# A change to a kernel

A Trainium2 kernel in raw Bass. Each change is traced through the code before it is run; then its result is given, and at the end why.

## The inputs

From the reference program:

~~~python
D_MODEL = 1024
BATCH = 1
SEQ = 256
DEPTH = 2
GRID_W = 64
CTX_LEN = 256
N_MIXERS = 2
EXPAND = 2
D_INNER = EXPAND * D_MODEL
HG_HEAD_DIM = 128
HG_HEADS = D_INNER // HG_HEAD_DIM
HG_CHUNK = 32
N_HG_LAYERS = (DEPTH + 1) // 2
MLA_NOPE_DIM = 128
MLA_ROPE_DIM = 64
MLA_V_DIM = 128
MLA_HEADS = D_INNER // MLA_V_DIM
MLA_Q_RANK = D_MODEL // 4
MLA_KV_RANK = D_MODEL // 8
MLA_SCALE = (MLA_NOPE_DIM + MLA_ROPE_DIM) ** -0.5
N_MLA_LAYERS = DEPTH // 2
ROPE_THETA = 10000.0
ROPE_AXIS_DIM = MLA_ROPE_DIM // 2
Q_BLOCK = 128
NORM_EPS = 1e-6
N_Q_HEADS = 8
N_KV_HEADS = 2
HEAD_DIM = 64
Q_PER_KV = N_Q_HEADS // N_KV_HEADS
ATTN_WIDTH = N_Q_HEADS * HEAD_DIM
KV_WIDTH = N_KV_HEADS * HEAD_DIM
WINDOW = 128
BLOCK = 128
ROPE_BASE = 10000.0
POOL_GROUPS = 4
POOL_GROUP_DIM = 64
POOL_WIDTH = POOL_GROUPS * POOL_GROUP_DIM
POOL_WINDOWS = (2, 4, 8, 16)
FOURIER_GROUPS = 4
FOURIER_GROUP_DIM = 64
FOURIER_WIDTH = FOURIER_GROUPS * FOURIER_GROUP_DIM
N_BRANCHES = 3
D_FF = 2816
def setup_inputs(seed=0):
    out = dict(first_inputs(seed))
    for name, value in second_inputs(seed + 1).items():
        if name != "x":
            out[name + "_2"] = value
    return out
def setup_inputs(seed=0):
    import zlib
    import numpy as np
    out = dict(_drawn_inputs(seed))
    spreads = {}
    factors = {'mla_qa_norm': 2.774,
     'ctx_2': 4.292,
     'norm_mix_2': 8.0,
     'norm_ffn_2': 8.0,
     'attn_sink_2': 8.0,
     'pool_scale_2': 8.0}
    for name, (base, spread) in spreads.items():
        noise = np.random.default_rng([zlib.crc32(name.encode()), seed]).standard_normal(out[name].shape)
        drawn = base * np.exp(spread * noise) if base else spread * noise
        out[name] = __import__('jax').numpy.asarray(drawn.astype(out[name].dtype))
    for name, factor in factors.items():
        out[name] = (out[name] * factor).astype(out[name].dtype)
    return out
~~~

## The kernel

This version passes the check below. Parts that the changes do not touch are left out, as marked.

~~~python
import concourse.bass as bass
from concourse import mybir
from contextlib import ExitStack, contextmanager
import numpy as np
D = 1024
KT = D // 128
CTX = 256
LAT = 256
T = CTX + LAT
NG = T // 128
EPS = 1e-6
HG_HEADS = 16
# ... lines 13 to 33 left out
class Steps:
    def __init__(self, eng, sem):
        self.eng, self.sem, self.n = eng, sem, 0
# ... lines 37 to 41 left out
    def link(self, ins):
        self.mark(ins)
        self.settle()
# ... lines 45 to 56 left out
class Ring:
# ... lines 58 to 62 left out
    def stage(self, name, slots, words, turns, parts, first_slot=0, at=0, total=None, turned=0, order=None):
# ... lines 64 to 66 left out
        for j in range(slots):
            lo, hi = at + j * words, at + (j + 1) * words
# ... lines 69 to 86 left out
    def fill(self, sp, name, copies, between=None):
# ... lines 88 to 117 left out
def build(nc, w, const, out):
    F32, I32 = mybir.dt.float32, mybir.dt.int32
    ALU, ACT, AX = mybir.AluOpType, mybir.ActivationFunctionType, mybir.AxisListType.X
    V, S, PE = nc.vector, nc.scalar, nc.tensor
    ctx = ExitStack()
    with ctx:
        def sb(name, words, dt=F32):
            return ctx.enter_context(nc.sbuf_tensor(name, [128, words], dt))[:, :]
        def sem(name):
            return ctx.enter_context(nc.semaphore(name))
        ps = ctx.enter_context(nc.psum_tensor("ps", [128, 8, 512], F32))[:, :, :]
# ... lines 129 to 131 left out
        xT = sb("xT", KT * T).rearrange("p (k t) -> p k t", k=KT)
        T_hg = xT.rearrange("p k t -> p (k t)").rearrange("p (s k t) -> p s k t", s=4, k=4)
        x_apart = nc.dram_tensor("x_apart", (128, KT * T), F32, kind="Internal").ap()
        hT = sb("hT", KT * T).rearrange("p (k t) -> p k t", k=KT)
        ring_mem = sb("ring_mem", Ring.WORDS)
        ident = sb("ident", 128)
        ones = sb("ones1024", 128)
        VEC = 520
        vecs = sb("vecs", VEC)
        COND, PRE, POST, MIX, FFN, FINAL, OG, QAG, KVG, PSC, ADAB, MODB, CONV = (
# ... lines 142 to 148 left out
        rstd = sb("rstd", T)
        root = sb("root", T)
# ... lines 151 to 161 left out
        at = Place()
# ... lines 163 to 165 left out
        at = Place()
# ... lines 167 to 187 left out
        at = Place()
# ... lines 189 to 206 left out
        at = Place()
# ... lines 208 to 230 left out
        poolm = at(2 * 4 * 256).rearrange("p (s g t) -> p s g t", s=2, g=4)
# ... lines 232 to 242 left out
        P1_mg = root
        up_free = pooled_at
        ctx2_in = view(pooled, (D, 2), (1, D))
        at = Place()
# ... lines 247 to 252 left out
        at = Place(up_free)
        S_up = at(2 * 4 * 512).rearrange("p (b s k n) -> p b s k n", b=2, s=4, k=4)
        T_up = at(3 * 4 * 256).rearrange("p (s k t) -> p s k t", s=3, k=4)
        U_up = at(3 * 256).rearrange("p (s t) -> p s t", s=3)
        P1_up = root
# ... lines 258 to 263 stand in the diff
        x_loaded, ctx2_loaded, vec_loaded, tab_loaded, msk_loaded = sem("x_loaded"), sem("ctx2_loaded"), sem("vec_loaded"), sem("tab_loaded"), sem("msk_loaded")
        dve_step, act_step, pool_step = sem("dve_step"), sem("act_step"), sem("pool_step")
        vec_turned, vec_ready, x_turned, x_copied = sem("vec_turned"), sem("vec_ready"), sem("x_turned"), sem("x_copied")
        rows_kept, mod_turned, coef_ready = sem("rows_kept"), sem("mod_turned"), sem("coef_ready")
# ... lines 268 to 273 left out
        squared, stat_summed, root_ready, normed, h_ready = (
            sem("squared"), sem("stat_summed"), sem("root_ready"), sem("normed"), sem("h_ready"))
# ... lines 276 to 282 left out
        y_kept, x_added, half_full = sem("y_kept"), sem("x_added"), sem("half_full")
# ... lines 284 to 297 left out
        mg_full, gates_ready, mg_read, y_ready, out_full = (
            sem("mg_full"), sem("gates_ready"), sem("mg_read"), sem("y_ready"), sem("out_full"))
# ... lines 300 to 302 left out
            sem("one_full"), sem("two_full"), sem("five_full"), sem("six_full"), sem("seven_full"))
        one_kept, two_kept, five_kept, seven_kept = sem("one_kept"), sem("two_kept"), sem("five_kept"), sem("seven_kept")
        s3_ready, s2_ready, s4_ready, t_ready, u_ready, whole_ready = (
# ... lines 306 to 311 stand in the diff
        ring.stage("hg_in", 5, 2048, PAIRS, [1] * 5)
        ring.stage("hg_out", 4, 2048, 2, [1] * 4)
        ring.stage("mla_a", 2, 2048, 1, [1, 2], first_slot=4, at=8192)
# ... lines 315 to 317 left out
        for l in range(2):
            ring.stage(f"in{l}", 5, 2048, 1, [1, 4, 4, 1, 1])
            ring.stage(f"merge{l}", 4, 2048, 4, [1, 1, 1, 4])
            ring.stage(f"out{l}", 4, 2048, 1, [1] * 4)
            ring.stage(f"up{l}", 4, 2048, 6, [2] * 4, first_slot=2, at=4096, total=FT, turned=2)
# ... lines 323 to 333 stand in the diff
            if name == "out":
# ... lines 335 to 344 stand in the diff
        def halves(l):
            n = T - CTX * l
            return [("_a", 0, n // 2), ("_b", n // 2, n)]
        h_base = {name: 8 * sum(p for _, p in HNORMS[:n]) for n, (name, _) in enumerate(HNORMS)}
        h_end = {name: h_base[name] + 8 * p for name, p in HNORMS}
        def norm_scalar(act, name, src, sq, n, between=lambda: None, at=0):
            k_n = dict(NORMS)[name]
            for k in range(k_n):
                S.activation(sq(k), src(k), ACT.Square).then_inc(squared, 1)
            between()
            if name in QUARTERED:
                act.wait_ge(quarters_summed, QUARTERED.index(name) + 1)
                act.wait_ge(normed, sq_base[name])
                S.activation(root[:, at:at + n], stat(name, n), ACT.Copy).then_inc(quarters_kept, 1)
            act.wait_ge(stat_summed, norm_no[name] + 1)
            if norm_no[name]:
                act.wait_ge(normed, sq_base[name])
            S.activation(root[:, at:at + n], stat(name, n), ACT.Sqrt, bias=eps, scale=32.0 if name in QUARTERED else 8.0 / k_n).then_inc(root_ready, 1)
        def quarters_tensor(pe, name, sq, n):
            pe.wait_ge(root_ready, norm_no[name])
            for k in range(8):
                pe.wait_ge(squared, sq_base[name] + k + 1)
                c = k % 4 * 32
                mm = PE.matmul(stat(name, n)[c:c + 32, :], ones[:, 0:32], sq(k), start=k < 4, stop=k >= 4)
            mm.then_inc(quarters_summed, 1)
        def whole_tensor(pe, name, n, at=0):
            pe.wait_ge(quarters_kept, QUARTERED.index(name) + 1)
            PE.matmul(stat(name, n), ones, root[:, at:at + n], start=True, stop=True).then_inc(stat_summed, 1)
        def norm_tensor(pe, name, sq, ones_, n):
            k_n = dict(NORMS)[name]
            if norm_no[name]:
                pe.wait_ge(root_ready, norm_no[name])
            for k in range(k_n):
                pe.wait_ge(squared, sq_base[name] + k + 1)
                mm = PE.matmul(stat(name, n), ones_, sq(k), start=k == 0, stop=k == k_n - 1)
            mm.then_inc(stat_summed, 1)
        def norm_vector(dve, st, name, n, at=0):
            dve.wait_ge(root_ready, norm_no[name] + 1)
            st.link(V.reciprocal(rstd[:, at:at + n], root[:, at:at + n]))
        def modulate_coef(st, scale, gain):
            V.scalar_tensor_tensor(coef, scale, 1.0, view(gain, (1, 8), (0, 2)), ALU.add, ALU.mult).then_inc(coef_ready, 1)
        def normed_vector(name, src, c0, c1, at=0):
            for k in range(8):
                V.tensor_tensor(hT[:, k, c0:c1], src(k), rstd[:, at:at + c1 - c0], ALU.mult).then_inc(normed, 1)
# ... lines 389 to 415 left out
        def mod_keep_scalar(act, number, bank, full, count):
# ... lines 417 to 419 left out
            S.activation(mod_rows, bank[:, 0:256], ACT.Copy).then_inc(rows_kept, 1)
# ... lines 421 to 425 left out
        def mod_add_vector(dve, number, bank, dst, group, bias):
            dve.wait_ge(mod_turned, number + 1)
            V.tensor_tensor(view(dst, (4, 4), (2, 2), (1, 2), at=group * 16), view(bank, (32, 4), (128, 2), (1, 2), at=256),
                            view(vecs, (2, 4), (1, 2), (0, 2), at=group * 8 + bias), ALU.add).then_inc(mod_ready, 1)
# ... lines 430 to 437 left out
        def modulate_scalar(act, name, shift, halves):
            act.wait_ge(coef_ready, coef_no[name] + 1)
            for k in range(8):
                act.wait_ge(normed, sq_base[name] + k + 1)
                for c in halves:
                    cols = slice(c * 256, c * 256 + 256)
                    S.activation(hT[:, k, cols], hT[:, k, cols], ACT.Identity, scale=coef[:, k, c:c + 1],
                                 bias=shift[:, k, c:c + 1]).then_inc(h_ready, 1)
        def modulate_part_scalar(act, name, part, shift, cols, c):
            act.wait_ge(coef_ready, coef_no[name] + 1)
            for k in range(8):
                act.wait_ge(normed, sq_base[name + part] + k + 1)
                S.activation(hT[:, k, cols], hT[:, k, cols], ACT.Identity, scale=coef[:, k, c:c + 1],
                             bias=shift[:, k, c:c + 1]).then_inc(h_ready, 1)
# ... lines 452 to 463 left out
        eps = sb("eps", 1)
# ... lines 465 to 480 left out
        def _(sp):
# ... lines 482 to 494 left out
            def mod_load(i, h):
                name, l, group = mod_tiles(i, h // 2)
                k0 = h % 2 * 4
                sp.dma_start(mod_mem, wk[name][l][:, k0:k0 + 4, bass.ds(group * MOD_COLS, MOD_COLS)]).then_inc(mod_loaded, 16)
# ... lines 499 to 503 left out
            sp.wait_ge(x_copied, KT)
            sp.dma_start(x_apart, xT.rearrange("p k t -> p (k t)")).then_inc(x_saved, 16)
# ... lines 506 to 530 left out
            sp.dma_start(xT.rearrange("p k t -> p (k t)"), x_apart).then_inc(x_back, 16)
# ... lines 532 to 553 left out
            def late_load(n):
# ... lines 555 to 558 left out
                elif n >= 3:
# ... lines 560 to 566 left out
            for l in range(2):
# ... lines 568 to 575 left out
                def merge(j, t):
                    if j < 3:
                        return [(strip(f"merge{l}", j, 8), wk["w_in_2"][l][:, :, bass.ds(t * 256 + (1280 + MG_ORDER[j] * 1024), 256)])]
                    s = strip(f"merge{l}", 3, 8)
                    cols = bass.ds(t * 256, 256)
# ... lines 581 to 584 left out
                ring.fill(sp, f"out{l}", lambda j, t: [(strip(f"out{l}", j, 8), wk["w_out_2"][l][:, :, j * 256:j * 256 + 256])])
                ring.fill(sp, f"up{l}", lambda j, f: [
                    (strip(f"up{l}", j, 8)[:, :, 0:128], wk["w_up_2"][l][:, :, f * 128:f * 128 + 128]),
# ... lines 588 to 593 stand in the diff
                sp.dma_start(out[0][g * 128:g * 128 + 128, :], o_out[:, g, :]).then_inc(out_stored, 16)
            sp.wait_ge(out_stored, 32)
        def wait_h(pe, name, k):
            pe.wait_ge(h_ready, h_base[name] + dict(HNORMS)[name] * (k + 1))
# ... lines 598 to 602 left out
        def ada_group_tensor(pe, t):
            for j in range(4):
# ... lines 605 to 616 left out
                elif j == 1:
# ... lines 618 to 1318 left out
                        ffn_norm_tensor(pe, l, "_a")
        def ffn_norm_tensor(pe, l, part):
            _, lo, hi = halves(l)["_a_b".index(part) // 2]
            pe.wait_ge(x_added, x_part(l, "out", part, 1 if part == "_a" else 7))
# ... lines 1323 to 1330 left out
        def up_tensor(pe, l):
# ... lines 1332 to 1339 left out
            def plain(f, between=lambda: None):
# ... lines 1341 to 1345 left out
                product(f, "P1", wj[:, 0:4, 0:128], hT[:, 0:4, a], (lambda k: wait_h(pe, f"ffn{l}_a", k)) if f == 0 else None)
                between()
                product(f, "P2", wj[:, 4:8, 0:128], hT[:, 4:8, a], (lambda k: wait_h(pe, f"ffn{l}_a", 4 + k)) if f == 0 else None)
            def third(f):
                pe.wait_ge(sums_ready, FT * l + f + 1)
                return product(f, "P3", S_up[:, f % 2, 3], hT[:, 4:8, b], (lambda k: wait_h(pe, f"ffn{l}_b", 4 + k)) if f == 0 else None)
# ... lines 1352 to 1378 left out
            ffn_norm_tensor(pe, l, "_b")
            for f in range(FT):
                if f == 0:
                    plain(1, lambda: whole_tensor(pe, f"ffn{l}_b", hw, at=hw))
                    pe.wait_ge(root_ready, norm_no[f"ffn{l}_b"] + 1)
# ... lines 1384 to 1388 left out
        def late_sum_tensor(pe, n):
# ... lines 1390 to 1393 left out
            if n >= 4:
                pe.wait_ge(x_added, x_part(0, "down", "_a", 3 if n == 4 else 7))
# ... lines 1396 to 1404 left out
        def down_tensor(pe, l):
            n = T - CTX * l
            name = f"down{l}"
            late_sums = {(0, 2, 0): 0, (0, 3, 6): 1, ("_a", 0, 6): 2, ("_a", 1, 20): 3, ("_a", 3, 12): 4, ("_b", 3, 4): 5} if l == 0 else {}
            late_turns = {(0, 2, 9): 0, (0, 3, 14): 1, ("_a", 0, 16): 2, ("_a", 2, 6): 3, ("_a", 3, 20): 4} if l == 0 else {}
# ... lines 1410 to 1426 left out
            for part, lo, hi in halves(l):
                for j in range(4):
                    ring.wait_loaded(pe, name, j, 1)
                    if part == "_b":
                        pe.wait_ge(x_added, x_part(l, "down", "_a", j))
                    if l == 0 and j == 3:
                        pe.wait_ge(mod_ready, LATE_FIRST + (4 if part == "_a" else 5))
# ... lines 1434 to 1441 stand in the diff
                        mm.then_inc(out_full, 1)
                        continue
                    strip_used(mm)
                    if j == 0:
                        pe.wait_ge(x_added, x_part(l, "down", "_a", 4))
# ... lines 1447 to 1461 stand in the diff
            pe.wait_ge(tab_loaded, 16)
            pe.wait_ge(x_loaded, 32)
            for k in range(KT):
                if k >= 4:
                    pe.wait_ge(x_copied, k - 3)
                for g in range(NG):
                    mm = PE.transpose(ps[:, k % 4, g * 128:g * 128 + 128], x_in[:, g, k * 128:k * 128 + 128], ident)
# ... lines 1469 to 1471 left out
            for n, rows in enumerate(VROWS):
                bank, col = (6, at_) if n < 5 else (4, 0)
                mm = PE.transpose(ps[:, bank, col:col + rows], v_in[n][0:rows, :], ident[0:rows, 0:rows])
                at_ += rows
            mm.then_inc(vec_turned, 1)
            norm_tensor(pe, "hg_pre", lambda k: hT[:, k, :], ones, T)
# ... lines 1478 to 1481 left out
            pe.wait_ge(x_copied, KT)
# ... lines 1483 to 1517 left out
            for idx, count in enumerate((4, 4, 4, 4, 4, 4, 4, 3, 6, EARLY)):
# ... lines 1519 to 1527 left out
            for l in range(2):
                n, c0 = T - CTX * l, CTX * l
                in_tensor(pe, l)
                attend_tensor(pe, l, lambda: spectra_tensor(pe, l))
                branches_tensor(pe, l)
                merge_tensor(pe, l)
# ... lines 1534 to 1541 stand in the diff
            m = idx % 2
            first_turn = isinstance(i, int) and i == 0
            if idx < 4:
# ... lines 1545 to 1549 left out
                S.activation(k_st[:, d, m * T:m * T + T], bank, ACT.Sigmoid, scale=-1.0).then_inc(act_freed, 1)
            elif idx < 8:
# ... lines 1552 to 1554 left out
            else:
                S.activation(v_st[:, 2 * m:2 * m + 2, :], bank, ACT.Copy).then_inc(act_freed, 1)
# ... lines 1557 to 1559 left out
        def hg_one_scalar(act, i, j):
# ... lines 1561 to 1565 left out
            S.activation(P1_hg, ps[:, 0, 0:256], ACT.Copy).then_inc(one_kept, 1)
        def hg_seven_scalar(act, i, j):
            act.wait_ge(seven_full, nth(i, j))
            S.activation(P57_hg[:, 256:512], ps[:, 1, 256:512], ACT.Copy).then_inc(seven_kept, 1)
        def hg_two_scalar(act, i, j):
# ... lines 1571 to 1576 left out
            S.activation(hg_part(j, 0, 256), ps[:, 0, 0:256], ACT.Copy).then_inc(two_kept, 1)
        def hg_five_scalar(act, i, j):
            act.wait_ge(five_full, nth(i, j))
            S.activation(P57_hg[:, 0:256], ps[:, 1, 0:256], ACT.Copy).then_inc(five_kept, 1)
        def hg_signed_scalar(act, i, j):
            act.wait_ge(whole_ready, nth(i, j))
            if j in (0, 3):
                S.activation(k_st[:, 1 - j // 3, :], hg_whole[j], ACT.Sigmoid, scale=-1.0).then_inc(act_freed, 1)
# ... lines 1585 to 1593 left out
        def hg_keys_scalar(act, i, term):
# ... lines 1595 to 1599 left out
            S.activation(view(K_c, (2 * h, PC // (2 * h)), (h, 2), (1, h)), comb(Kw, h), ACT.Copy).then_inc(kc_ready, 1)
# ... lines 1601 to 1604 left out
        def hg_turn_scalar(act, i):
            for n in range(4):
                act.wait_ge(kt_full, i * 4 + n + 1)
                d, half = divmod(n, 2)
                S.activation(kTw[:, d, half * 4:half * 4 + 4, :], ps[:, turned_banks(i)[n % 2], :], ACT.Copy).then_inc(kt_free, 1)
        def hg_square_scalar(act, i):
            for hd in range(2):
                act.wait_ge(o_full, raised(i * 2 + hd + 1))
                S.activation(o_sq[:, hd, :], ps[:, OB[hd], :], ACT.Square).then_inc(o_squared, 1)
        def hg_mean_scalar(act, i):
            for hd in range(2):
                act.wait_ge(ms_full, i * 2 + hd + 1)
                S.activation(hg_root[hd], ps[:, mean_banks(i)[hd], :], ACT.Sqrt, bias=eps, scale=8.0).then_inc(rt_ready, 1)
# ... lines 1618 to 1623 left out
        def hg_close_scalar(act):
            for j in range(4):
                wait_strip(act, "hg_out", j, 0)
                S.activation(hT[:, j, :], ps[:, YB[j], :], ACT.Copy).then_inc(y_kept, 1)
            for h in range(2):
# ... lines 1629 to 1631 left out
                for j in range(4):
# ... lines 1633 to 1636 left out
                    S.activation(hT[:, 4 + j, cols], ps[:, 4 - 4 * h + j, 0:256], ACT.Copy).then_inc(y_kept, 1)
                post_scalar(act, "hg_post" + part, [k + 1 + (4 * h if k >= 4 else 0) for k in range(8)], y_sq[:, :, cols], lo)
                def src(k):
                    act.wait_ge(x_added, 8 * h + k + 1)
# ... lines 1641 to 1643 left out
        def mla_close_scalar(act):
            def keep(t):
                for j in range(4):
                    wait_strip(act, "mla_out", j, t)
                    S.activation(hT[:, 4 * t + j, CTX:T], ps[:, 4 - 4 * t + j, 0:LAT], ACT.Copy).then_inc(y_kept, 1)
            keep(0)
            def ctx2(k):
                act.wait_ge(x_copied, KT + k // 2 + 1)
# ... lines 1652 to 1661 left out
        def mla_scalar(act):
# ... lines 1663 to 1701 left out
            def exps(u):
# ... lines 1703 to 1705 left out
                for hd in range(2):
                    ins = S.activation(Pm[:, u % 2, hd, :], ps[:, u % 2 * 2 + hd, :], ACT.Exp, scale=MLA_SCALE,
                                       bias=stm[:, u % 2, 1, hd:hd + 1], accum_out=stm[:, u % 2, 2, hd:hd + 1])
# ... lines 1709 to 1741 left out
        def attend_scalar(act, l):
            b = base(l)
            units = att_units(l)
            def exps(u):
# ... lines 1746 to 1750 left out
                for c in range(n):
                    h2, k0 = c * nk // T, c * nk % T
                    S.activation(sc[:, u % 2, h2, k0:k0 + nk], ps[:, att_banks(u) + h2, k0:k0 + nk], ACT.Exp, scale=ATT_SCALE,
                                 bias=stb[:, u % 2, 1, c:c + 1], accum_out=stb[:, u % 2, 3, c:c + 1])
# ... lines 1755 to 1772 left out
        def branches_scalar(act, l):
# ... lines 1774 to 1782 left out
            for gp in range(2):
                act.wait_ge(br_full, b["br"] + 6 + gp)
                S.activation(brT[:, 4 + gp, l * 256:T], ps[:, (3, 6)[gp], l * 256:T], ACT.Identity,
                             scale=vecs[:, PSC + 2 * l + gp:PSC + 2 * l + gp + 1]).then_inc(br_act_kept, 1)
            four(1)
        def merge_scalar(act, l):
            n = T - CTX * l
            hw = n // 2
            for s in range(MS):
                t, i = divmod(s, 3)
                wait_strip(act, f"merge{l}", i, t)
                S.activation(P1_mg[:, 0:hw], mg_region(l, s, "P1", hw), ACT.Copy).then_inc(mg_one_kept, 1)
# ... lines 1795 to 1799 left out
        def up_scalar(act, l):
# ... lines 1801 to 1804 left out
            for f in range(FT):
                act.wait_ge(strips_used, ring.stages[f"up{l}"]["first"] + f + 1)
                S.activation(P1_up[:, 0:n // 2], up_region(f, "P1", n // 2), ACT.Copy).then_inc(p1_kept, 1)
# ... lines 1808 to 1810 left out
                for part in range(2):
                    S.activation(acc[:, f % 2 * 2 + part, 0:n], C_up[f % 2][:, part, 0:n], ACT.Identity,
                                 scale=tap(l, 1, f, part)).then_inc(tap_ready, 1)
# ... lines 1814 to 1817 left out
        def _(act):
# ... lines 1819 to 1821 left out
            act.dma_start(sink, bass.AP(w["attn_sink_2"].tensor, 0, [[0, 128], [1, 16]])).then_inc(vec_loaded, 16)
            def first_rows():
                mod_keep_scalar(act, 0, ps[:, 4, :], strips_used, ring.stages["ada0"]["first"] + 4)
            def conditions():
                act.wait_ge(vec_ready, 1)
                S.activation(sil, vecs[:, 0:32], ACT.Sigmoid).then_inc(sig_c, 1)
# ... lines 1828 to 1880 left out
            def x_ready(l, name, part, cols):
                def src(k):
                    act.wait_ge(x_added, x_part(l, name, part, k))
                    return xT[:, k, cols]
                return src
            for l in range(2):
                c0 = CTX * l
                if l == 1:
                    for c, part in enumerate(("_a", "_b")):
                        cols = slice(c * 256, c * 256 + 256)
# ... lines 1891 to 1896 left out
                        norm_scalar(act, "mix1" + part, x_ready(0, "down", part, cols), lambda k: hT[:, k, cols], 256, late_rows, at=c * 256)
# ... lines 1898 to 1901 left out
                merge_scalar(act, l)
                for c, (part, lo, hi) in enumerate(halves(l)):
                    cols = slice(c0 + lo, c0 + hi)
# ... lines 1905 to 1917 stand in the diff
            if not first:
                dve.wait_ge(kt_full, i * 4)
            V.tensor_copy(Kw[:, 0:PC], k_st[:, 1, :])
# ... lines 1921 to 1924 left out
            V.tensor_tensor(view(Qw, (PC, 2), (1, PC)), view(q_st, (0, 2), (1, PC)), f_st, ALU.mult)
            if not first:
                dve.wait_ge(ms_full, i * 2)
            V.tensor_tensor(k_sum, k_st[:, 0, :], k_st[:, 1, :], ALU.add).then_inc(unpacked, 1)
        def hg_scores_vector(dve, st, i, term):
# ... lines 1930 to 1941 left out
            V.tensor_tensor(comb(Kw, h), comb(Kw, h), view(Tw, (2 * h, n), (-PC - h, 2), (0, h), at=PC + h), ALU.mult)
            dve.wait_ge(lv_full, i * 16 + 2 * term + 2)
            V.tensor_tensor(comb(Qw, h), comb(Qw, h), view(Tw, (2 * h, n), (PC - h, 2), (0, h), at=h), ALU.mult).then_inc(merged, 1)
# ... lines 1945 to 1948 left out
            st.link(V.tensor_tensor(view(Tw, (PC, 2), (2 * h, n)), view(Tw, (PC, 2), (2 * h, n)),
                                    view(Tw, (PC, 2), (2 * h, n), at=h), ALU.mult))
        def hg_states_vector(dve, st, i):
            for s in range(3):
                dve.wait_ge(st_full, i * 3 + s + 1)
                for hd in range(2):
                    for d in range(2):
# ... lines 1956 to 1959 left out
                        else:
                            tot = Tw[:, d * PC + (hd * 4 + CHAIN[d][s]) * 128:][:, 0:1]
                            ins = V.scalar_tensor_tensor(dst, St[:, d, hd, s - 1, :], tot, src, ALU.mult, ALU.add)
# ... lines 1963 to 1966 left out
        def hg_turned_vector(dve):
            a, b = slice(0, 256), slice(256, 512)
            dve.wait_ge(h_ready, h_end["hg_pre"])
# ... lines 1970 to 1981 left out
        def hg_gather_vector(dve, st, i, j):
# ... lines 1983 to 1986 left out
            V.tensor_tensor(P1_hg, P1_hg, ps[:, 0, 256:512], ALU.add).then_inc(u_ready, 1)
# ... lines 1988 to 1995 left out
            V.tensor_tensor(hg_part(j, 256, 512), hg_part(j, 256, 512), ps[:, 1, :], ALU.add).then_inc(whole_ready, 1)
            if j < 3:
                hg_sums_vector(dve, st, i, j + 1)
        def hg_read_gate_vector(dve, i, m):
            dve.wait_ge(sig_ready, i * 4 + (m + 1))
            V.tensor_tensor(view(oz, (1, T), at=(i * 2 + m) * T), z_hg[:, m * T:m * T + T], sg[:, m, :], ALU.mult).then_inc(dve_freed, 1)
        def hg_query_gate_vector(dve, i, m):
            dve.wait_ge(sig_ready, i * 4 + (m + 3))
            V.tensor_tensor(q_st[:, m * T:m * T + T], q_st[:, m * T:m * T + T], sg[:, m, :], ALU.mult).then_inc(dve_freed, 1)
        def hg_gate_vector(dve, i, idx):
# ... lines 2006 to 2009 left out
            if idx < 6:
                if idx == 4 and not first_turn:
                    dve.wait_ge(lv_full, i * 16 - 14)
                V.tensor_tensor(q_st[:, m * T:m * T + T], bank, sg[:, m, :], ALU.mult).then_inc(dve_freed, 1)
            else:
                V.tensor_tensor(view(oz, (1, T), at=(i * 2 + m) * T), bank, sg[:, m, :], ALU.mult).then_inc(dve_freed, 1)
# ... lines 2016 to 2018 left out
        def hg_read_vector(dve, st, i):
            for hd in range(2):
                zs = view(oz, (1, T), at=(i * 2 + hd) * T)
                st.link(V.tensor_tensor(zs, ps[:, OB[hd], :], zs, ALU.mult))
                V.scalar_tensor_tensor(zs, zs, vecs[:, OG:OG + 1], hg_root[hd], ALU.mult, ALU.mult).then_inc(o_ready, 1)
# ... lines 2024 to 2035 left out
        def hg_mods_vector(dve, i, s_):
            name, l, group = mod_tiles(i, s_)
            dst, bias = mod_target(name, l)
# ... lines 2039 to 2252 left out
        def out_vector(dve, l, part):
            c0 = CTX * l
            h, lo, hi = [(h, lo, hi) for h, (p, lo, hi) in enumerate(halves(l)) if p == part][0]
            for k in range(8):
# ... lines 2257 to 2262 left out
                add_gated(k, ps[:, 4 * h + k // 2, k % 2 * w_:k % 2 * w_ + w_], c0 + lo, mod_b[l][:, 16 + k, c:c + 1]).then_inc(x_added, 1)
        def up_turned_vector(dve, st, l):
            a, b, hw = up_halves(l)
            dve.wait_ge(h_ready, h_end[f"ffn{l}_b"])
# ... lines 2267 to 2275 left out
        def up_vector(dve, st, l):
            n, ns = T - CTX * l, 2 - l
            hw = n // 2
            def gather(f):
# ... lines 2280 to 2294 left out
                V.tensor_tensor(C[:, 0, hw:n], U(2), P("P3"), ALU.add).then_inc(c_ready, 1)
            def conv(f):
                dve.wait_ge(tap_ready, 2 * (FT * l + f + 1))
                dve.wait_ge(c_ready, FT * l + f + 1)
                for k, (d0, s0) in ((0, (1, 0)), (2, (0, 1))):
                    for part in range(2):
                        dst = view(acc, (256, ns), (1, 255), at=(f % 2 * 2 + part) * T + d0)
                        src = C_up[f % 2][:, part, 0:n].rearrange("p (s t) -> p s t", s=ns)[:, :, s0:s0 + 255]
                        ins = V.scalar_tensor_tensor(dst, src, tap(l, k, f, part), dst, ALU.mult, ALU.add)
# ... lines 2304 to 2307 left out
            def hidden(f):
# ... lines 2309 to 2311 left out
                V.tensor_tensor(hid[:, f, 0:n], acc[:, 2 * j, 0:n], sgf[:, j, 0:n], ALU.mult).then_inc(hid_ready, 1)
# ... lines 2313 to 2328 left out
        def late_pieces(dve, late, n0, n1):
            for n in range(n0, n1):
# ... lines 2331 to 2337 left out
                for k in range(2):
                    if q or k:
                        late.settle()
                    for c in late_conds(m):
# ... lines 2342 to 2344 left out
                        if q or k:
                            late.mark(V.scalar_tensor_tensor(dst, src, cond, dst, ALU.mult, ALU.add))
                        else:
                            late.mark(V.tensor_scalar(dst, src, cond, None, ALU.mult))
        def late_add(dve, n):
            mod_add_vector(dve, LATE_FIRST + n, late_bank(n), mod_b[1], LATE[n], MODB + 48)
        def down_first_vector(dve, l, late):
            for j in range(4):
# ... lines 2353 to 2355 left out
                        late_add(dve, j - 1)
                        late_pieces(dve, late, (8, 12)[j - 1], (9, 13)[j - 1])
                wait_strip(dve, f"down{l}", j, 0)
# ... lines 2359 to 2368 stand in the diff
                    wait_strip(dve, f"down{l}", j, 1)
                c = h if l == 0 else 1
                add_gated(4 + j, ps[:, 4 - 4 * h + j, 0:hi - lo], c0 + lo, mod_b[l][:, 44 + j, c:c + 1]).then_inc(x_added, 1)
                if l == 0 and part == "_a":
# ... lines 2373 to 2377 left out
        def _(dve):
            st, late = Steps(dve, dve_step), Steps(dve, late_summed)
            V.memset(ones, 1.0 / 1024)
            V.memset(eps, EPS)
# ... lines 2382 to 2384 left out
            for n, raised_sem in enumerate((rt_ready, o_ready, z_kept, pt_kept, pv_kept, gates_ready, mg_read, y_ready, hid_ready, o_full)):
# ... lines 2386 to 2388 left out
            def columns_in(k):
                dve.wait_ge(x_turned, k + 1)
                V.tensor_copy(xT[:, k, :], ps[:, k % 4, :]).then_inc(x_copied, 1)
            for k in range(KT):
                columns_in(k)
            dve.wait_ge(vec_turned, 1)
            V.tensor_copy(vecs[:, 0:432], ps[:, 6, 0:432])
            V.tensor_copy(vecs[:, 432:520], ps[:, 4, 0:88]).then_inc(vec_ready, 1)
            dve.wait_ge(sig_c, 1)
            dve.wait_ge(vec_ready, 1)
            V.tensor_tensor(view(sil_cols, (16, 2), (1, 2), (2, 8)), view(sil, (16, 2), (8, 2), (1, 8)),
                            view(vecs, (16, 2), (8, 2), (1, 8)), ALU.mult).then_inc(sil_ready, 1)
# ... lines 2401 to 2448 left out
            dve.wait_ge(h_ready, h_end["hg_pre"])
# ... lines 2450 to 2453 left out
            for c, part in enumerate(("_a", "_b")):
# ... lines 2455 to 2458 left out
                dve.wait_ge(x_added, 8 * c + 8)
                normed_vector("mla_pre" + part, lambda k: xT[:, k, cols], lo, lo + 256, at=lo)
            mla_vector(dve, st)
            dve.wait_ge(h_ready, h_end["mla_pre_b"])
# ... lines 2463 to 2465 left out
            dve.wait_ge(x_copied, KT + 4)
            normed_vector("mix0_a", lambda k: xT[:, k, 0:CTX], 0, CTX)
            post_vector(dve, st, "mla_post", 1)
            norm_vector(dve, st, "mix0_b", LAT, at=CTX)
            dve.wait_ge(x_added, 24)
            normed_vector("mix0_b", lambda k: xT[:, k, CTX:T], CTX, T, at=CTX)
            for l in range(2):
# ... lines 2473 to 2478 left out
                dve.wait_ge(h_ready, h_end[f"mix{l}_b"])
                modulate_coef(st, mod_b[l][:, 32:40, :], vecs[:, FFN + 8 * l:FFN + 8 * l + 8])
                for part, lo, hi in halves(l):
                    out_vector(dve, l, part)
                    norm_vector(dve, st, f"ffn{l}{part}", hi - lo, at=lo)
                    normed_vector(f"ffn{l}{part}", lambda k: xT[:, k, c0 + lo:c0 + hi], c0 + lo, c0 + hi, at=lo)
# ... lines 2485 to 2487 left out
                if l == 0:
                    dve.wait_ge(h_ready, h_end["ffn0_b"])
                    modulate_coef(st, mod_b[1][:, 8:16, :], vecs[:, MIX + 8:MIX + 16])
                for c, (part, lo, hi) in enumerate(halves(l)):
                    down_vector(dve, l, part, late)
                    if l == 0:
                        norm_vector(dve, st, "mix1" + part, 256, at=lo)
                        normed_vector("mix1" + part, lambda k: xT[:, k, lo:hi], lo, hi, at=lo)
                        if c == 0:
                            late_pieces(dve, late, 20, 24)
# ... lines 2498 to 2508 stand in the diff
            wait_apart(pool, act_freed, i * 6 + 4)
            nc.gpsimd.tensor_copy(Tw, f_st.rearrange("p d c -> p (d c)"))
            if not (isinstance(i, int) and i == 0):
# ... lines 2512 to 2515 left out
        def _(pool):
            pool.dma_start(ident, const["ident"]).then_inc(tab_loaded, 16)
# ... lines 2518 to 2532 left out
            for dst, name in ((cosb, "cosb"), (sinb, "sinb"), (rotb, "rotb"), (cosm, "cosm"), (sinm, "sinm"), (rotm, "rotm"),
                              (amask, "amask"), (poolm, "poolm"), (dftm, "dftm"), (dftc, "dftc")):
# ... lines 2535 to 2540 left out
            steps = Steps(pool, pool_step)
            steps.n = 1
            G = nc.gpsimd
            for l in range(2):
                a, b, hw = up_halves(l)
                h_rest, h_top = hT[:, 4:8, b], hT[:, 0:4, b]
                pool.wait_ge(h_ready, h_end[f"mix{l}_b"])
# ... lines 2548 to 2573 left out
def tables():
# ... lines 2575 to 2608 left out
    for g, win in enumerate((2, 4, 8, 16)):
        for u in range(LAT):
            lo, hi = max(u - win // 2, 0), min(u - win // 2 + win, LAT)
# ... lines 2612 to 2645 left out
~~~

## The check

Each version is built for the chip and then run in the instruction-level simulator with its race detector on. The run must end, and the outputs must be finite and agree with the reference within bounds. A version can fail by a data race, a semaphore race, a deadlock, NaN or inf, wrong values, a read of memory that it has not written, or a refusal by the build. The simulator fills memory that was never written with NaN and refuses most reads of bytes that still belong to an earlier tile.

## Change 1, to the kernel above

~~~diff
--- before.py
+++ after.py
@@ -258,6 +258,12 @@
         o_out = acc.rearrange("p b t -> p (b t)").rearrange("p (g d) -> p g d", g=2)
         late_w = [arena[:, up_free + j * 2048:up_free + (j + 1) * 2048].rearrange("p (k n) -> p k n", k=2) for j in range(3)]
         late_x = [arena[:, FT * T + b * 2048:FT * T + (b + 1) * 2048].rearrange("p (c n) -> p c n", c=2) for b in range(2)]
+        FINAL_BANK = (6, 4)
+        FINAL_PIECES = (((0, 0, 512), (1, 0, 512)), ((0, 0, 512), (1, 0, 384), (1, 384, 512)))
+        fin_sq, fin_part, fin_sum, fin_root, fin_rstd = (lambda g, n: root[:, 16 * g + n:16 * g + n + 1], lambda g: root[:, 16 * g + 4:16 * g + 5],
+                                                         lambda g: root[:, 16 * g + 5:16 * g + 6], lambda g: root[:, 16 * g + 6:16 * g + 7],
+                                                         lambda g: rstd[:, g:g + 1])
+        fin_gain = poolm.rearrange("p s g t -> p (s g t)")[:, 0:1024]
         sel = sb("sel", 63)
         loaded = [sem(f"slot{j}_loaded") for j in range(6)]
         strips_used = sem("strips_used")
@@ -306,6 +312,8 @@
             sem("s3_ready"), sem("s2_ready"), sem("s4_ready"), sem("t_ready"), sem("u_ready"), sem("whole_ready"))
         x_saved, x_back = sem("x_saved"), sem("x_back")
         tap_ready, conv_ready, sf_ready, hid_ready = sem("tap_ready"), sem("conv_ready"), sem("sf_ready"), sem("hid_ready")
+        fin_squared, fin_summed, fin_rooted, fin_inverted, fin_gained, gain_loaded = (
+            sem("fin_squared"), sem("fin_summed"), sem("fin_rooted"), sem("fin_inverted"), sem("fin_gained"), sem("gain_loaded"))
         o_turned, out_kept, out_copied, out_stored = sem("o_turned"), sem("out_kept"), sem("out_copied"), sem("out_stored")
         ring = Ring(ring_mem, loaded, strips_used)
         ring.stage("ada0", 4, 2048, 1, [1] * 4)
@@ -323,11 +331,11 @@
             ring.stage(f"down{l}", 4, FT * 128, 2, [1] * 4)
         NORMS = [("hg_pre", 8), ("hg_post_a", 8), ("mla_pre_a", 8), ("hg_post_b", 8), ("mla_pre_b", 8), ("qa", 2), ("kva", 1),
                  ("mix0_a", 8), ("mla_post", 8), ("mix0_b", 8), ("ffn0_a", 8), ("ffn0_b", 8), ("mix1_a", 8), ("mix1_b", 8), ("ffn1_a", 8), ("ffn1_b", 8),
-                 ("final_a", 8), ("final_b", 8)]
+                 ]
         norm_no = {name: n for n, (name, _) in enumerate(NORMS)}
         sq_base = {name: sum(k for _, k in NORMS[:n]) for n, (name, _) in enumerate(NORMS)}
         HNORMS = [("hg_pre", 2), ("mla_pre_a", 1), ("mla_pre_b", 1), ("mix0_a", 1), ("mix0_b", 1), ("ffn0_a", 1), ("ffn0_b", 1), ("mix1_a", 1), ("mix1_b", 1),
-                  ("ffn1_a", 1), ("ffn1_b", 1), ("final_a", 1), ("final_b", 1)]
+                  ("ffn1_a", 1), ("ffn1_b", 1)]
         coef_no = {name: n for n, name in enumerate(("hg_pre", "mla_pre", "mix0", "ffn0", "mix1", "ffn1"))}
         XB = dict(hg_out=0, mla_out=16, out0=24, down0=40, out1=52, down1=68)
         def x_part(l, name, part, k):
@@ -335,10 +343,10 @@
                 return XB[f"out{l}"] + (8 if part == "_b" else 0) + k + 1
             return XB[f"down{l}"] + (4 if part == "_b" and k >= 4 else 0) + k + 1
         QUARTERED = ["hg_post_a", "mla_pre_a", "hg_post_b", "mix0_a", "mla_post", "mix0_b", "ffn0_a", "ffn0_b", "mix1_a", "mix1_b",
-                     "ffn1_a", "ffn1_b", "final_a"]
+                     "ffn1_a", "ffn1_b"]
         STATS = {"hg_post_a": (4, 0), "mla_pre_a": (5, 0), "hg_post_b": (6, 0), "mla_pre_b": (7, 0),
                  "kva": (6, 0), "mix0_a": (4, 0), "mla_post": (6, 0), "mix0_b": (7, 0), "ffn0_a": (0, 0), "ffn0_b": (7, 0), "mix1_a": (4, 0), "mix1_b": (6, 0), "ffn1_a": (0, 0), "ffn1_b": (7, 0),
-                 "final_a": (4, 0), "final_b": (5, 0)}
+                 }
         def stat(name, n):
             bank, col = STATS.get(name, (STAT, 0))
             return ps[:, bank, col:col + n]
@@ -588,6 +596,7 @@
                     (strip(f"up{l}", j, 8)[:, :, 128:256], wk["w_up_2"][l][:, :, f * 128 + D_FF:f * 128 + D_FF + 128])])
                 ring.fill(sp, f"down{l}", lambda j, t: [(strip(f"down{l}", j, FT), wk["w_down_2"][l][:, :, bass.ds(t * 512 + j * 128, 128)])],
                           late_loads if l == 0 else None)
+            sp.dma_start(fin_gain, bass.AP(w["norm_final_2"].tensor, 0, [[0, 128], [1, 1024]])).then_inc(gain_loaded, 16)
             for g in range(2):
                 sp.wait_ge(out_kept, g + 1)
                 sp.wait_ge(out_copied, g + 1)
@@ -1434,8 +1443,8 @@
                     wj = strip(name, j, FT)
                     for k in range(FT):
                         late((part, j, k))
-                        if part == "_b" and j == 1 and k == 4:
-                            whole_tensor(pe, ("mix1_a", "final_a")[l], hi - lo)
+                        if l == 0 and part == "_b" and j == 1 and k == 4:
+                            whole_tensor(pe, "mix1_a", hi - lo)
                         mm = PE.matmul(ps[:, (4 if part == "_a" else 0) + j, 0:hi - lo], wj[:, k, :], hid[:, k, lo:hi],
                                        start=k == 0, stop=k == FT - 1)
                     if part == "_a":
@@ -1447,15 +1456,14 @@
                         if l == 0:
                             quarters_tensor(pe, "mix1_a", lambda k: hT[:, k, 0:CTX], CTX)
                         else:
-                            quarters_tensor(pe, "final_a", lambda k: hT[:, k, 0:128], 128)
-                    if j == 2 and l == 1:
-                        final_tensor(pe, "_a")
-        def final_tensor(pe, part):
+                            final_tensor(pe, "_a", range(KT))
+                            final_tensor(pe, "_b", range(4))
+        def final_tensor(pe, part, pieces):
             g = "_a_b".index(part) // 2
-            for k in range(KT):
-                wait_h(pe, "final" + part, k)
-                mm = PE.transpose(ps[:, (6, 2)[g] + k // 4, k % 4 * 128:k % 4 * 128 + 128], hT[:, k, g * 128:g * 128 + 128], ident)
-                if k % 4 == 3:
+            for k in pieces:
+                pe.wait_ge(x_added, x_part(1, "down", part, k))
+                mm = PE.transpose(ps[:, FINAL_BANK[g] + k // 4, k % 4 * 128:k % 4 * 128 + 128], xT[:, k, CTX + g * 128:CTX + g * 128 + 128], ident)
+                if k % 4 == 3 or (g == 1 and k == 6):
                     mm.then_inc(o_turned, 1)
         @block.tensor
         def _(pe):
@@ -1534,8 +1542,7 @@
                 out_tensor(pe, l)
                 up_tensor(pe, l)
                 down_tensor(pe, l)
-            norm_tensor(pe, "final_b", lambda k: hT[:, k, 128:256], ones, 128)
-            final_tensor(pe, "_b")
+            final_tensor(pe, "_b", range(4, KT))
         def hg_project_scalar(act, i, idx):
             wait_projected(act, i, idx)
             bank = ps[:, idx % 2, :]
@@ -1905,13 +1912,15 @@
                     norm_scalar(act, f"ffn{l}{part}", x_ready(l, "out", part, cols), lambda k: hT[:, k, lo:hi], hi - lo, at=lo)
                     modulate_part_scalar(act, f"ffn{l}", part, mod_b[l][:, 24:32, :], cols, c if l == 0 else 1)
                 up_scalar(act, l)
-            for g, (part, lo, hi) in enumerate(halves(1)):
-                norm_scalar(act, "final" + part, x_ready(1, "down", part, slice(CTX + lo, CTX + hi)), lambda k: hT[:, k, lo:hi], 128, at=lo)
-                for k in range(8):
-                    act.wait_ge(normed, sq_base["final" + part] + k + 1)
-                    S.activation(hT[:, k, lo:hi], hT[:, k, lo:hi], ACT.Identity, scale=vecs[:, FINAL + k:FINAL + k + 1]).then_inc(h_ready, 1)
-                act.wait_ge(o_turned, 2 * g + 2)
-                S.activation(o_out[:, g, 512:1024], ps[:, (6, 2)[g] + 1, :], ACT.Copy).then_inc(out_copied, 1)
+            for g in range(2):
+                for n, (b, lo, hi) in enumerate(FINAL_PIECES[g]):
+                    act.wait_ge(o_turned, 2 * g + n + 1)
+                    S.activation(hT[:, 3 * g + n, lo:hi], ps[:, FINAL_BANK[g] + b, lo:hi], ACT.Square, accum_out=fin_sq(g, n)).then_inc(fin_squared, 1)
+                act.wait_ge(fin_summed, g + 1)
+                S.activation(fin_root(g), fin_sum(g), ACT.Sqrt, bias=eps, scale=1.0 / 1024).then_inc(fin_rooted, 1)
+                act.wait_ge(fin_inverted, g + 1)
+                act.wait_ge(fin_gained, g + 1)
+                S.activation(o_out[:, g, 0:512], o_out[:, g, 0:512], ACT.Copy, scale=fin_rstd(g)).then_inc(out_copied, 1)
         def hg_unpack_vector(dve, st, i):
             first = isinstance(i, int) and i == 0
             dve.wait_ge(act_freed, i * 6 + 4)
@@ -2359,10 +2368,32 @@
                 for c in range(l, 2):
                     ins = add_gated(j, ps[:, j, (c - l) * 256:(c - l) * 256 + 256], c * 256, mod_b[l][:, 40 + j, c:c + 1])
                 ins.then_inc(x_added, 1)
+        def final_gain_vector(dve, g):
+            if g == 0:
+                dve.wait_ge(gain_loaded, 16)
+            dve.wait_ge(o_turned, 2 * g + 1)
+            V.tensor_tensor(o_out[:, g, 0:512], ps[:, FINAL_BANK[g], :], fin_gain[:, 0:512], ALU.mult).then_inc(fin_gained, 1)
+        def final_vector(dve, steps, g):
+            dve.wait_ge(fin_squared, 2 * g + 2)
+            if g == 0:
+                V.tensor_tensor(fin_sum(g), fin_sq(g, 0), fin_sq(g, 1), ALU.add).then_inc(fin_summed, 1)
+            else:
+                steps.link(V.tensor_tensor(fin_part(g), fin_sq(g, 0), fin_sq(g, 1), ALU.add))
+                dve.wait_ge(fin_squared, 5)
+                V.tensor_tensor(fin_sum(g), fin_part(g), fin_sq(g, 2), ALU.add).then_inc(fin_summed, 1)
+            dve.wait_ge(fin_rooted, g + 1)
+            V.reciprocal(fin_rstd(g), fin_root(g)).then_inc(fin_inverted, 1)
+            dve.wait_ge(fin_inverted, g + 1)
+            V.scalar_tensor_tensor(o_out[:, g, 512:1024], ps[:, FINAL_BANK[g] + 1, :], fin_rstd(g), fin_gain[:, 512:1024],
+                                   ALU.mult, ALU.mult).then_inc(out_kept, 1)
         def down_vector(dve, l, part, late):
             c0 = CTX * l
             h, lo, hi = [(h, lo, hi) for h, (p, lo, hi) in enumerate(halves(l)) if p == part][0]
             for j in range(4):
+                if l == 1 and part == "_b" and j == 1:
+                    final_gain_vector(dve, 0)
+                    final_vector(dve, None, 0)
+                    final_gain_vector(dve, 1)
                 if part == "_a":
                     dve.wait_ge(out_full, 8 * l + 4 + j + 1)
                 else:
@@ -2498,11 +2529,8 @@
                             late_add(dve, 4)
                         else:
                             late_add(dve, 5)
-                    else:
-                        norm_vector(dve, st, "final" + part, 128, at=lo)
-                        normed_vector("final" + part, lambda k: xT[:, k, CTX + lo:CTX + hi], lo, hi, at=lo)
-                        dve.wait_ge(o_turned, 2 * c + 1)
-                        V.tensor_copy(o_out[:, c, 0:512], ps[:, (6, 2)[c], :]).then_inc(out_kept, 1)
+                    elif c == 1:
+                        final_vector(dve, st, 1)
         def move_pool(pool, i):
             if not (isinstance(i, int) and i == 0):
                 pool.wait_ge(st_ready, i)
~~~

### Trace

1. Hunks in order.
 - Names: `FINAL_BANK = (6, 4)`, `FINAL_PIECES`, one-column views in `root` and `rstd`, and `fin_gain` over `poolm` (2·4·256 = 2048 words, first 1024 used).
 - Six new semaphores.
 - `final_a`/`final_b` leave NORMS, HNORMS, QUARTERED and STATS.
 - SP adds a broadcast load of `norm_final_2` into `fin_gain`.
 - In `down_tensor`, the whole-sum of `final_a` goes. After part `_b`, j = 0, the transposes of raw `xT` are issued for `_a` (8) and `_b` (4); the last four come after the down product. `o_turned` gets an extra increment at g = 1, k = 6.
 - ACT: Square with `accum_out`, Sqrt, then a scaled Copy.
 - DVE: `final_gain_vector` and `final_vector`.

2. Arithmetic. Previously the normalised, gained h was transposed. Now x is transposed, tokens become partitions, and the sum of squares runs along the free axis. `scale=1.0 / 1024` with `bias=eps` gives sqrt(mean + eps), and `reciprocal` inverts it. Half 0 is x·gain by DVE, then ·rstd by ACT; half 1 is (x·rstd)·gain. Both match the RMS norm. Gain must vary along the free axis on every partition, and the AP `[[0, 128], [1, 1024]]` does that. Values are right.

3. Does removing `final_*` shift counts? They stood last in NORMS and HNORMS and last in QUARTERED, so earlier `norm_no`, `sq_base`, `h_base` and quarter indices are unchanged. The `normed`, `h_ready` and `squared` producers for them go together with their consumers in the printed lines. Left-out lines are not judged.

4. Is `poolm` free when SP overwrites it? The load follows the down1 fill, whose second turn has to reuse slots, so SP has passed `strips_used` values raised by PE in the down phase. The exact wait is in left-out `fill` lines. The pooling matmuls of `branches_tensor(pe, 1)` come earlier on PE, and matmuls complete in order. Does another arena view cover it? The table is loaded by Pool ahead of the layer loop and used in both layers, so it must survive layer 0's up and down. The offset itself is left out. DVE waits `gain_loaded` ≥ 16 before its first use, a full count for one DMA.

5. `x_added` for l = 1, base 68: k = 0..3 raise it to 69..72, `_a` k = 4..7 to 73..76, `_b` k = 4..7 to 77..80. PE's `_a` transposes wait 69..76. DVE reaches 76 from `out_full` increments issued before `_b`. The early `_b` transposes wait 69..72, and the first-half add writes all 256 columns. The late ones wait 77..80. Data in `xT` is complete at each transpose.

6. Deadlock? After `_b` j = 0, DVE waits at j = 1 for `o_turned` ≥ 1, `fin_squared` ≥ 2, `fin_rooted` ≥ 1, then `o_turned` ≥ 3. PE issues all three turned groups after `_b` j = 0 needing no more than 76. ACT does its two Squares on `o_turned` 1 and 2, then Sqrt on `fin_summed`. `fin_gained` is already 1. DVE then resumes j = 1..3, giving 78..80; PE finishes k = 4..7; ACT and DVE finish g = 1. SP gets `out_kept` and `out_copied` 2 each. No cycle.

7. Counts: `o_turned` is raised at a3, a7, b3, b6, b7, so 1..5. ACT waits `2 * g + n + 1` = 1, 2, 3, 4, 5. DVE waits 1 and 3. `fin_squared` is waited at 2, then 4 and 5. Each semaphore has a single producing engine, in order, so there is no ambiguity.

8. Scratch. `root` columns 0..6 and 16..22 also held `P1_up`, which DVE read in the up phase. ACT writes them only after `o_turned` ≥ 1, which follows PE's wait on DVE's later `x_added`. The sums are linked by `fin_summed` and, for `fin_part`, by `steps.link`; `None` is passed only for g = 0, where it is not touched. The Square outputs use `hT` k = 0, 1, 3, 4, 5, disjoint and past the up matmuls.

9. PSUM reuse against the down product: banks 6, 7 and 4, 5 held part `_a`, whose reads by DVE end with 76, and PE waits 76 at `_a` k = 7. But k = 0 waits only 69: is bank 6 then still being read for `_a` j = 2? Just before, `pe.wait_ge(x_added, x_part(l, "down", "_a", 4))` gives 73 = j = 0 done. Transposes k = 0..3 into bank 6 wait at most 72. Bank 6 is `ps[:, 4 + 2]`, read by DVE for the add that raises 75. No printed wait before those four transposes gives 75. `_b` j = 0's wait is `x_part(..., 0)` = 69. The `_b` matmuls at j = 0 take a slot's time, but time is not an order. So PE may overwrite bank 6 columns 0:128 while, or before, DVE reads the channel-6 product from columns 0:128: a write-after-read with no edge, on the same bytes.

10. Could an indirect edge cover it? The `_b` j = 0 `wait_loaded` depends on SP filling the slot, and slot release is by PE's own `strip_used`, which does not carry DVE progress. `x_added` values waited on so far stop at 73. Bank 7 is safe in part: k = 4..7 wait 73..76, and k = 4 writes bank 7 after only 73, while DVE's `_a` j = 3 read raises 76. So bank 7 has the same gap. The `_b` transposes come after 76 and are safe. The old `final_tensor(pe, "_a")` came after j = 2 and behind `h_ready` for a norm of all eight pieces.

11. Bank sharing. At `o_turned` = 1 ACT squares bank 6 while DVE's gain multiply reads bank 6; nothing orders the two. The Trainium skill's PSUM page counts ACT and DVE reads in one bank and quadrant as a collision. For g = 1, at `o_turned` = 4 ACT reads bank 5 columns 0:384 while PE may transpose k = 7 into columns 384:512, released by 80 alone. That is a write against a read in one bank, unordered, even though the columns differ.

12. Operands: DVE takes one PSUM input per instruction; the transposes are fp32 of 128×128; the pointer scale on ACT's Copy is a `[128, 1]` operand. Nothing is plainly refused.

13. Weighing: arithmetic, counts and progress hold. The gap met first is PE's transpose into banks 6 and 7 ordered only after 73, against DVE reads that raise 75 and 76; the bank sharing of step 11 adds to it. In practice DVE may well be finished by then, but a race detector goes by order. The forecast is a data race.

Verdict before the run: it fails with a data race (chance of passing: 22 in 100).

### Result

The version failed with a data race.

~~~text
PsumBankConflict: PSUM bank conflict (core 0): PE WRITE(ps) and the earlier DVE READ(ps) both use PSUM bank 6, partitions 0-31, and nothing orders them: the earlier instruction is DVE instruction #2231 and engine PE is only synchronized with DVE instructions through #2229.
Prior Instruction I-13500 : DVE TensorScalarPtr wait:S[out_full]>=15 out=[dt.float32@xT_set+3328:[[4096, 128], [1, 128]]] in=[dt.float32@ps_set+3072:[[4096, 128], [1, 128]], dt.float32@mod_b1_set+93:[[96, 128], [1, 1]], dt.float32@xT_set+3328:[[4096, 128], [1, 128]]] op0=AluOpType.mult reverse0=False op1=AluOpType.add reverse1=False apply_transpose=False is_tensor_scalar_addr=False is_scalar_tensor_tensor=True is_tensor_tensor_scan=False negate_second_output=False  update:S[x_added]++1
Current Instruction I-7845 :  PE Matmult wait:S[x_added]>=69 out=[dt.float32@ps_set+3072:[[4096, 128], [1, 128]]] in=[dt.float32@ident_set:[[128, 128], [1, 128]], dt.float32@xT_set+256:[[4096, 128], [1, 128]]] start_tensor_calc=True stop_tensor_calc=True is_transpose=True tile_size=(128, 128) tile_position=(0, 0) 
~~~

## Trying a fix

Step 9 found it: DVE #2231 waits `out_full` 15, reads bank 6 and raises 75; PE is ordered through #2229, which raises 73. A wait for 76 frees banks 6 and 7 together. Step 11's two unordered same-bank pairs also get waits on `fin_squared`.

~~~diff
--- before.py
+++ after.py
@@ -1457,4 +1457,5 @@
                             quarters_tensor(pe, "mix1_a", lambda k: hT[:, k, 0:CTX], CTX)
                         else:
+                            pe.wait_ge(x_added, x_part(l, "down", "_a", 7))
                             final_tensor(pe, "_a", range(KT))
                             final_tensor(pe, "_b", range(4))
@@ -1463,4 +1464,6 @@
             for k in pieces:
                 pe.wait_ge(x_added, x_part(1, "down", part, k))
+                if g == 1 and k == 7:
+                    pe.wait_ge(fin_squared, 4)
                 mm = PE.transpose(ps[:, FINAL_BANK[g] + k // 4, k % 4 * 128:k % 4 * 128 + 128], xT[:, k, CTX + g * 128:CTX + g * 128 + 128], ident)
                 if k % 4 == 3 or (g == 1 and k == 6):
@@ -2373,4 +2376,5 @@
                 dve.wait_ge(gain_loaded, 16)
             dve.wait_ge(o_turned, 2 * g + 1)
+            dve.wait_ge(fin_squared, 2 * g + 1)
             V.tensor_tensor(o_out[:, g, 0:512], ps[:, FINAL_BANK[g], :], fin_gain[:, 0:512], ALU.mult).then_inc(fin_gained, 1)
         def final_vector(dve, steps, g):
~~~

The wait for 76 puts every `_a` read by DVE before the transposes. `fin_squared` at 1 and 3 orders DVE's gain reads after ACT's Squares, and at 4 it orders the k = 7 transpose after the bank 5 Square. None of these waits needs work queued behind it, so no cycle arises. The remaining risk is a left-out reader of `poolm` or of another reused view. Chance of passing: 84 in 100.

The patched version passed the check.

The pass confirms that ordering PE behind 76 removes the reported conflict. It does not show that either `fin_squared` hunk was needed, since no run tested one alone, and the patched version was not run on a chip. The patch cures the fault. It gives up the overlap of the first transposes with DVE's last `_a` adds, of ACT's and DVE's reads of banks 6 and 4, and of the k = 7 transpose with ACT's Square. The first wait is a little later than the rule needs: the transposes into bank 6 need 75, and 76 is needed only before k = 4, the first write to bank 7.

## Why change 1 failed

The deciding rule is in the message and in the Trainium skill's PSUM page: engines must be ordered per bank and quadrant. In the passing kernel the wait for k = 4 guarded `quarters_tensor` for `final_a`, whose STATS bank is 4, read by that add; the transposes came at j = 2, behind `h_ready`. The page has a TensorE write against a VectorE read raise `PSUM_COLLISION` and corrupt reads, so a run on the chip can go wrong when the two overlap. It also goes wrong if the transpose lands first, because both use columns 0:128 and DVE then adds the transposed x in place of the product.

The trace in hindsight. Step 9 decided it, and step 10's bank 7 gap recounts too: k = 4 to 6 wait 73 to 75, while the read raises 76. The failing run stopped before that gap and before step 11's two conflicts. The patched version closes all of them: DVE's gain waits `fin_squared`, so ACT's Square of bank 6 comes first, and k = 7 waits `fin_squared` >= 4, after ACT's read of bank 5. For g = 1 the gain's wait, `fin_squared` >= 3, also orders ACT and DVE in bank 4, which step 11 did not name. Step 4 rested on the left-out `fill` and arena offset, and step 3 in part on left-out lines; the patched version's pass supports both.

To carry over. When work is moved up behind an existing wait and writes other PSUM banks, recount which bank's last read that semaphore value covers; a wait that suffices for the data read need not cover the banks written.
